# A change to a kernel

A Trainium2 kernel in raw Bass. Each change is traced through the code before it is run; then its result is given, and at the end why.

## The inputs

From the reference program:

~~~python
D_MODEL = 1024
BATCH = 1
SEQ = 1024
DEPTH = 2
DEC_BATCH = 8
DEC_SEQ = 8
PAST_LEN = 8192
PAGE_SIZE = 128
GLA_HEADS = 4
GLA_DK = 32
GLA_DV = 64
GLA_WIDTH = GLA_HEADS * GLA_DV
GLA_LOWRANK = 16
GLA_GATE_TAU = 16.0
GLA_CHUNK = 32
LRU_WIDTH = 256
LRU_BLOCKS = 4
LRU_BLOCK_W = LRU_WIDTH // LRU_BLOCKS
CONV_WIDTH = 4
LRU_C = 8.0
MLA_HEADS = 8
MLA_NOPE = 64
MLA_ROPE = 32
MLA_V = 64
MLA_WIDTH = MLA_HEADS * MLA_V
MLA_Q_LORA = 256
MLA_KV_LORA = 128
ROPE_THETA = 10000.0
ATTN_Q_BLOCK = 128
MIX_WIDTH = GLA_WIDTH + LRU_WIDTH + MLA_WIDTH
D_FF = -(-8 * D_MODEL // (3 * 256)) * 256
DEEPNORM_ALPHA = (2.0 * DEPTH) ** 0.25
DEEPNORM_BETA = (8.0 * DEPTH) ** -0.25
IN_SIZES = (GLA_HEADS * GLA_DK, GLA_HEADS * GLA_DK, GLA_WIDTH, GLA_WIDTH, GLA_LOWRANK,
            LRU_WIDTH, LRU_WIDTH, MLA_Q_LORA, MLA_KV_LORA, MLA_ROPE)
IN_COLS = sum(IN_SIZES)
kernel_name = 'hybrid_gla_rglru_mla_deepnorm_adaln_step'
~~~

The reference program's inputs, by name, type and shape:

~~~text
x_prompt: float32 [1, 1024, 1024]
x_sample: float32 [8, 8, 1024]
c_prompt: float32 [1, 1024]
c_sample: float32 [8, 1024]
state_gla: float32 [2, 8, 4, 32, 64]
state_lru: float32 [2, 8, 256]
state_conv: float32 [2, 8, 3, 256]
cache_ckv: float32 [2, 640, 128, 128]
cache_krope: float32 [2, 640, 128, 32]
page_table: int32 [8, 64]
ln_in_g: float32 [1024]
ln_in_b: float32 [1024]
w_ada: float32 [2, 1024, 6144]
b_ada: float32 [2, 6144]
w_in: float32 [2, 1024, 1712]
gla_w_gate: float32 [2, 16, 128]
gla_b_gate: float32 [2, 128]
gla_norm_g: float32 [2, 64]
lru_conv_w: float32 [2, 4, 256]
lru_conv_b: float32 [2, 256]
lru_w_a: float32 [2, 4, 64, 64]
lru_b_a: float32 [2, 256]
lru_w_x: float32 [2, 4, 64, 64]
lru_b_x: float32 [2, 256]
lru_lambda: float32 [2, 256]
mla_q_norm_g: float32 [2, 256]
mla_w_uq: float32 [2, 256, 8, 96]
mla_kv_norm_g: float32 [2, 128]
mla_w_uk: float32 [2, 128, 8, 64]
mla_w_uv: float32 [2, 128, 8, 64]
w_out: float32 [2, 1024, 1024]
ln1_g: float32 [2, 1024]
ln1_b: float32 [2, 1024]
ffn_w_gu: float32 [2, 1024, 5632]
ffn_w_down: float32 [2, 2816, 1024]
ln2_g: float32 [2, 1024]
ln2_b: float32 [2, 1024]
~~~

## The kernel

This version passes the check below. Parts that the changes do not touch are left out, as marked.

~~~python
from contextlib import ExitStack
import numpy as np
import concourse.bass as bass
from concourse import mybir
F32 = mybir.dt.float32
BF16 = mybir.dt.bfloat16
F32R = mybir.dt.float32r
I32 = mybir.dt.int32
ALU = mybir.AluOpType
ACT = mybir.ActivationFunctionType
AX = mybir.AxisListType
P = 128
# ... lines 13 to 18 stand in the diff
T = TP + TS
NBLK = 9
SMP = NBLK - 1
GROUPS = [(0, 384), (384, 384), (768, 320)]
PAST, PAGE = 8192, 128
H_GLA, DK, DV = 4, 32, 64
LOWRANK = 16
TAU = 16.0
GC = 32
# ... lines 28 to 41 left out
CA = 512
CB = LOWRANK + QL + L + ROPE
B_DQ, B_KV, B_KR = LOWRANK, LOWRANK + QL, LOWRANK + QL + L
Q_ADA, Q_LN1G, Q_LN1B, Q_LN2G, Q_LN2B = 0, 48, 56, 64, 72
# ... lines 46 to 52 stand in the diff
    return P if blk < SMP else TS
def constants(n_phys):
    c = np.zeros((P, C_N), np.float32)
# ... lines 56 to 59 left out
        same = t[:, None] // ch == t[None, :] // ch
# ... lines 61 to 79 left out
    for b in range(NBLK):
        n = rows(b)
        c[:n, C_RT + b * 32:C_RT + b * 32 + HALF] = cos[b * P:b * P + n]
        c[:n, C_RT + b * 32 + HALF:C_RT + b * 32 + 32] = sin[b * P:b * P + n]
    c[64:96, C_RC:C_RC + T] = np.concatenate([cos.T, cos.T])
# ... lines 85 to 90 stand in the diff
def build(nc, a, out, n_phys):
    ctx = ExitStack()
    with ctx:
        base0 = -(-nc.sbuf_base // 64) * 64
        def at(name, off, shape, dt=F32):
            return nc.alloc_sbuf_tensor_at(name, shape, dt, offset=base0 + off)[:]
        o_xt, o_ht, o_c = 0, KD * T * 4, 2 * KD * T * 4
        XT = at("xT", o_xt, [P, KD, T])
        HT = at("hT", o_ht, [P, KD, T])
        CST = at("consts", o_c, [P, C_N])
# ... lines 101 to 104 left out
        CTT = at("cT", o, [P, KD, 9]); o += up(KD * 36)
        ADA = at("adaT", o, [P, 48, 9]); o += up(48 * 36)
        PRM = at("params", o, [P, Q_N]); o += up(Q_N * 4)
# ... lines 108 to 115 left out
        TMPF = at("ffn_sample_tmp", o, [P, 2, TS]); o += up(2 * TS * 4)
# ... lines 117 to 126 left out
        TOKA = at("gv_gg", o, [P, NBLK, CA]); o += up(NBLK * CA * 4)
# ... lines 128 to 130 left out
        end = nc.sbuf_usable_end - base0
# ... lines 132 to 136 left out
        PSUM = ctx.enter_context(nc.psum_tensor("psum", [P, 8, 512], F32))
        def bank(i, n=1):
            return PSUM[:, i:i + n, :].rearrange("p b x -> p (b x)")
# ... lines 140 to 143 left out
        def sem(name):
            s = held[-1].enter_context(nc.semaphore(name))
            taken.append(s.num)
            return s
# ... lines 148 to 171 left out
        def bc(ap, n):
            return ap.unsqueeze(len(ap.shape)).to_broadcast(list(ap.shape) + [n])
# ... lines 174 to 212 left out
        def ln_back(g_col, b_col, src, name, modulate=None):
# ... lines 214 to 240 left out
                def _(act):
                    ln_rows(None, None, act, src, tr, st, sq, nm, None)
                    act.wait_ge(xd, 1)
                    back(act, 0, lambda o, i, s, b: act.activation(o, i, ACT.Identity, bias=b, scale=s))
                    if modulate is not None:
                        act.wait_ge(ed, len(gg) // 2)
                        act.wait_ge(ea, len(gg) // 2)
                        for c in range(0, KD, 2):
                            modulate_prompt(act, c, *modulate)
# ... lines 250 to 279 left out
        def residual(eng, lk, done, tmp, ps, c, n, gate):
            t0, w = GROUPS[n]
            wp = min(t0 + w, TP) - t0
            ins = eng.scalar_tensor_tensor(XT[:, c, t0:t0 + wp], ps[:, 0:wp], ADA[:, gate + c, 0:1],
                                           XT[:, c, t0:t0 + wp], ALU.mult, ALU.add)
            if wp < w:
                tmp = tmp[:, c % 2, :]
                lk(eng.tensor_tensor(tmp.rearrange("p (b t) -> p b t", b=SB),
                                     ps[:, wp:w].rearrange("p (b t) -> p b t", b=SB),
                                     bc(ADA[:, gate + c, 1:9], ST), ALU.mult))
                ins = eng.tensor_tensor(XT[:, c, TP:T], XT[:, c, TP:T], tmp, ALU.add)
            ins.then_inc(done, 1)
        def three_passes(pe, o, wh, wl, xh, xl, first, last):
            wh, wl, xh, xl = (v.bitcast(F32R) for v in (wh, wl, xh, xl))
# ... lines 294 to 346 stand in the diff
            items = [("T", m, n) for m in range(6) for n in range(3)]
            items += [("A", b, 0) for b in range(NBLK)] + [("B", b, 0) for b in range(NBLK)]
            s_wi, s_p = [sem(f"w_in_{x}_in") for x in "012345AB"], sem("params_in")
            with nc.Block() as block:
                @block.sync
                def _(sp):
                    for m in range(6):
                        sp.dma_start(WT[:, :, m * P:m * P + P], of("w_in_T")[:, :, m * P:m * P + P]).then_inc(s_wi[m], 16)
                    sp.dma_start(WA, of("w_in_A")).then_inc(s_wi[6], 16)
# ... lines 356 to 361 stand in the diff
                        if kind == "T" and n == 0:
                            pe.wait_ge(s_wi[i], 16)
# ... lines 364 to 409 left out
                def _(act):
                    read(act, 0)
                @block.vector
                def _(dve):
                    read(dve, 1)
                @block.gpsimd
                def _(pool):
                    pool.memset(LXP[:, :, 0:3], 0.0)
        o = r2
        XC = at("xc", o, [P, 2, T]); o += up(2 * T * 4)
# ... lines 420 to 423 left out
        WLRU = at("w_lru", o, [P, 2, 2, P]); o += up(4 * P * 4)
# ... lines 425 to 431 left out
        def stage_lru():
            s_in, s_st, s_out = sem("lru_weights_in"), sem("conv_state_placed"), sem("lru_stored")
            s_xc, s_g, s_r, s_sp, s_l, s_e = (sem(x) for x in (
# ... lines 435 to 446 stand in the diff
                    sp.wait_ge(s_out, 32)
                @block.gpsimd
                def _(pool):
                    pool.wait_ge(s_in, 48)
# ... lines 451 to 459 left out
                    for c in range(2):
                        pool.wait_ge(s_r, 4 * (c + 1) + 2 * (c + 1))
# ... lines 462 to 478 stand in the diff
                    lk = chain(act, "lru_act")
                    lk(act.activation(SPL[:, 0, :], PRM[:, Q_LAM:Q_LAM + 2], ACT.Abs))
# ... lines 481 to 490 stand in the diff
                        act.wait_ge(s_l, c + 1)
                        act.activation(LA[:, c], LR[:, c], ACT.Exp, scale=-1.0).then_inc(s_e, 1)
                        act.wait_ge(s_e, 2 * c + 1)
                        act.activation(LR[:, c], LR[:, c], ACT.Tanh).then_inc(s_e, 1)
                    for c in range(2):
                        act.wait_ge(s_f, c + 1)
                        act.activation(LF[:, c], LF[:, c], ACT.Sqrt).then_inc(s_sq, 1)
                    act.activation(LG[:, 0], LG[:, 0], ACT.Gelu_apprx_tanh).then_inc(s_ge, 1)
                    act.activation(LG[:, 1], LG[:, 1], ACT.Gelu_apprx_tanh).then_inc(s_ge, 1)
# ... lines 500 to 505 stand in the diff
                    lk(dve.tensor_scalar(SP8, SP8, LRU_C, None, ALU.mult))
# ... lines 507 to 551 left out
        GB = at("log_forget", o, [P, NBLK, P]); o += up(NBLK * P * 4)
        GX = at("gla_tmp", o, [P, NBLK, H_GLA * DV]); o += up(NBLK * 256 * 4)
        OG = at("gla_o", o, [P, NBLK, H_GLA * DV]); o += up(NBLK * 256 * 4)
        EX = at("gla_exps", o, [P, 5, P]); o += up(5 * P * 4)
        EG = at("gla_chunk_decay", o, [P, 2, 8]); o += up(64)
        QB = at("gla_q_blocks", o, [P, H_GLA, P]); o += up(512 * 4)
        KP = at("gla_k_prime", o, [P, P]); o += up(512)
        Q2 = at("gla_q_inter", o, [P, P]); o += up(512)
        K2 = at("gla_k_inter", o, [P, P]); o += up(512)
# ... lines 561 to 563 left out
        UM = at("gla_update", o, [P, 2, 256]); o += up(2048)
        Q2M = at("gla_q_by_seq", o, [P, SB, TS]); o += up(SB * TS * 4)
        K2M = at("gla_k_by_seq", o, [TS, SB, P]); o += up(SB * P * 4)
# ... lines 567 to 571 left out
        assert o <= end, (o, end)
        def stage_gla():
# ... lines 574 to 584 stand in the diff
                    sp.dma_start(WG, of("gla_w_gate")).then_inc(s_in, 16)
                    sp.dma_start(BG, of("gla_b_gate")).then_inc(s_in, 16)
                    sp.dma_start(GN, of("gla_norm_g").partition_broadcast(P)).then_inc(s_in, 16)
                    sp.wait_ge(s_z, 2)
# ... lines 589 to 594 stand in the diff
                        sp.dma_start(of("gla_prompt")[b, :], SR[b, 0, DV * h:DV * h + DV]).then_inc(s_out, 16)
                        sp.dma_start(of("gla_sample")[b], SS0[b, :, DV * h:DV * h + DV]).then_inc(s_out, 16)
                    sp.wait_ge(s_out, 2 * H_GLA * 16)
                @block.gpsimd
                def _(pool):
                    lk = chain(pool, "gla_pool")
                    pool.memset(QB, 0.0).then_inc(s_z, 1)
                    pool.wait_ge(s_z, 1)
                    pool.memset(SS0, 0.0).then_inc(s_z, 1)
                    pool.wait_ge(s_z, 2)
                    lk(pool.memset(SR[:, 0, :], 0.0))
                    lk(pool.memset(GB[TS:P, SMP, :], 0.0))
                    lk(pool.memset(TOKA[TS:P, SMP, :], 0.0))
                    pool.memset(OG[TS:P, SMP, :], 0.0).then_inc(s_z, 1)
# ... lines 609 to 611 left out
                def _(pe):
                    pe.wait_ge(s_in, 48)
                    for blk in range(NBLK):
                        n = rows(blk)
                        if blk >= 2:
                            pe.wait_ge(s_gc, blk - 1)
# ... lines 618 to 624 stand in the diff
                    for blk in range(NBLK):
                        n, nch = rows(blk), chunks(blk)
                        cg, cl = (C_GP, C_LP) if blk < SMP else (C_GS, C_LS)
                        t0 = blk * P
                        if blk:
                            pe.wait_ge(s_f, blk)
                        pe.matmul(bank(0)[:, 0:2 * n + nch], GB[0:n, blk, :], CST[0:n, cg:cg + 2 * n + nch],
# ... lines 632 to 648 stand in the diff
                        for h in range(H_GLA):
# ... lines 650 to 655 stand in the diff
                                b = slice(GC * c, GC * c + GC)
                                ins = pe.matmul(bank(3)[b, 256:512], Q2[:, b], SR[:, c, :], start=False,
                                                stop=True, skip_group_check=True)
                        else:
                            pe.wait_ge(s_k2, 1)
                            for c in range(nch):
                                ins = pe.matmul(bank(3)[0:n, 256:512], Q2M[:, c, :], SS0[:, c, :], start=False,
# ... lines 663 to 680 stand in the diff
                    lk = chain(act, "gla_act")
                    for blk in range(NBLK):
                        n = rows(blk)
                        act.wait_ge(s_gt, blk + 1)
                        act.copy(GLT[:, blk % 2, 0:n], bank(blk % 2)[0:LOWRANK, 0:n]).then_inc(s_gc, 1)
                    act.wait_ge(s_gp, NBLK)
# ... lines 687 to 693 stand in the diff
                    act.activation(GX[:, :, 0:P], GX[:, :, 0:P], ACT.Ln, bias=1.0).then_inc(s_a, 1)
                    for blk in range(NBLK):
                        n, nch = rows(blk), chunks(blk)
                        if blk:
                            act.wait_ge(s_f, blk)
                        if blk >= 2:
                            act.wait_ge(s_s, blk - 1)
                        act.wait_ge(s_cum, blk + 1)
                        act.activation(EX[:, 2, 0:n], bank(0)[:, n:2 * n], ACT.Exp)
                        act.activation(EG[:, blk % 2, 0:nch], bank(0)[:, 2 * n:2 * n + nch], ACT.Exp)
                        act.activation(EX[0:n, 3, :], bank(1)[0:n, 0:P], ACT.Exp).then_inc(s_e, 1)
# ... lines 705 to 710 stand in the diff
                    for c in range(2):
# ... lines 712 to 718 stand in the diff
                    dve.wait_ge(s_a, 1)
# ... lines 720 to 726 stand in the diff
                    dve.wait_ge(s_in, 48)
                    dve.wait_ge(s_si, 64)
                    dve.wait_ge(s_z, 3)
                    for blk in range(NBLK):
                        n, nch = rows(blk), chunks(blk)
# ... lines 732 to 745 left out
                        if blk == SMP:
                            dve.tensor_tensor(Q2M, Q2[:, 0:n].unsqueeze(1).to_broadcast([P, SB, TS]),
                                              CST[:, C_CS:C_CS + 512].rearrange("p (b t) -> p b t", b=SB), ALU.mult)
                            for b in range(SB):
# ... lines 750 to 756 stand in the diff
                                          ALU.mult).then_inc(s_am, 1)
                        if blk < SMP:
                            dve.wait_ge(s_u, blk + 1)
                            if blk:
# ... lines 761 to 767 stand in the diff
                                                               ALU.mult, ALU.add)
                                if c < nch - 1:
                                    lk(ins)
                            ins.then_inc(s_s, 1)
                            dve.wait_ge(s_s, blk + 1)
                        dve.wait_ge(s_o, blk + 1)
                        lk(dve.tensor_copy(OG[0:n, blk, :], bank(3)[0:n, 0:256]))
                        dve.tensor_tensor(OG[0:n, blk, :], OG[0:n, blk, :], bank(3)[0:n, 256:512],
                                          ALU.add).then_inc(s_oc, 1)
                        if blk == SMP:
# ... lines 778 to 784 stand in the diff
                    dve.wait_ge(s_oc, NBLK)
                    lk(dve.tensor_tensor(GX, OG, OG, ALU.mult))
                    dve.tensor_reduce(GS, GX.rearrange("p b (h v) -> p (b h) v", h=H_GLA), AX.X,
                                      ALU.add).then_inc(s_n, 1)
                    dve.wait_ge(s_sg, 1)
                    lk(dve.reciprocal(GS, GS))
                    o4 = OG.rearrange("p b (h v) -> p (b h) v", h=H_GLA)
                    lk(dve.tensor_tensor(o4, o4, bc(GS, DV), ALU.mult))
# ... lines 793 to 798 stand in the diff
        CKS = at("ckv_sample", o, [TS, P]); o += up(512)
# ... lines 800 to 1394 left out
                def _(sp):
                    sp.dma_start(WO, of("w_out")).then_inc(s_w, 16)
                @block.tensor
                def _(pe):
                    pe.wait_ge(s_w, 16)
                    for g, (c, n) in enumerate(gg):
                        t0, w = GROUPS[n]
                        if g >= 8:
                            pe.wait_ge(s_ev, g - 7)
                        for k in range(KD):
                            ins = pe.matmul(bank(g % 8)[:, 0:w], WO[:, k, c * P:c * P + P], HT[:, k, t0:t0 + w],
                                            start=(k == 0), stop=(k == KD - 1))
                        ins.then_inc(s_mm, 1)
                @block.vector
                def _(dve):
                    lk = chain(dve, "out_dve")
                    for g, (c, n) in enumerate(gg):
                        dve.wait_ge(s_mm, g + 1)
                        residual(dve, lk, s_ev, TMPR, bank(g % 8), c, n, M_G1)
        PARTS = [(0, 6), (6, 12), (12, 17), (17, NF)]
        NKU = 6
        NSW = 3
        o = r1
        HH = at("h_hi", o, [P, KD, T]); o += up(KD * T * 4)
        HL = at("h_lo", o_ht, [P, KD, T])
        UH = at("ffn_act_hi", o, [P, NKU, T]); o += up(NKU * T * 4)
# ... lines 1421 to 1427 stand in the diff
            s_w = [sem(f"w_ffn_{i}_in") for i in range(NSW)]
# ... lines 1429 to 1435 stand in the diff
                    pieces += [("g", f, f0, KD), ("u", f, f0, KD)]
                pieces += [("d", c, f0, f1 - f0) for c in range(KD)]
# ... lines 1438 to 1440 left out
            seen, number = {"g": 0, "u": 0, "d": 0}, []
# ... lines 1442 to 1445 left out
            with nc.Block() as block:
                @block.sync
                def _(sp):
                    for i, (kind, c, f0, nk) in enumerate(pieces):
                        if i >= NSW:
                            sp.wait_ge(s_mm, 3 * (i - NSW + 1))
                        if kind == "d":
                            src = a["w_down"][bass.ds(layer[0], 1), c, :, f0:f0 + nk]
                        else:
# ... lines 1455 to 1474 stand in the diff
                        for k in range(nk):
                            if g == 0:
# ... lines 1477 to 1493 stand in the diff
                    for g, (i, n) in enumerate(gg):
# ... lines 1495 to 1498 left out
                def _(act):
                    def split(i):
                        nk = pieces[i][3]
                        act.wait_ge(s_w[i % NSW], 16 * (i // NSW + 1))
                        act.copy(WHI[:, i % NSW, 0:nk].bitcast(F32R), WRAW[:, i % NSW, 0:nk]).then_inc(s_wh, 1)
                    def group(g, i, n):
                        kind, f, f0, _ = pieces[i]
                        t0, w = GROUPS[n]
                        if kind == "g":
# ... lines 1508 to 1514 stand in the diff
                                     UT[:, f - f0, t0:t0 + w]).then_inc(s_uh, 1)
                    for k in range(KD):
                        act.copy(HH[:, k].bitcast(F32R), HT[:, k]).then_inc(s_hh, 1)
                    order(split, group)
                @block.vector
                def _(dve):
# ... lines 1521 to 1532 left out
                    def group(g, i, n):
                        kind, c, f0, _ = pieces[i]
                        t0, w = GROUPS[n]
# ... lines 1536 to 1542 stand in the diff
                            if n == 2:
                                rest(c, f0, 2)
                        elif kind == "d":
                            dve.wait_ge(s_mm, g + 1)
# ... lines 1547 to 1560 stand in the diff
        with nc.Block() as block:
            @block.sync
            def _(sp):
                sp.dma_start(CST, a["consts"]).then_inc(s_c, 16)
                sp.dma_start(CROW, a["c_rows"]).then_inc(s_c, 16)
                sp.dma_start(IBASE, a["idx_base"]).then_inc(s_c, 16)
                sp.dma_start(PT, a["page_of"]).then_inc(s_c, 16)
                sp.dma_start(Z[:, 0:SMP, :], a["x_prompt"].rearrange("(b p) d -> p b d", p=P)).then_inc(s_c, 16)
                sp.dma_start(Z[0:TS, SMP, :], a["x_sample"]).then_inc(s_c, 16)
                sp.dma_start(PRM[:, Q_LN1G:Q_LN1G + 16], a["ln_in"]).then_inc(s_c, 16)
                sp.wait_ge(s_c, 7 * 16)
            @block.scalar
            def _(act):
                act.wait_ge(s_c, 7 * 16)
                act.activation(SROW, CROW, ACT.Silu).then_inc(s_cv, 1)
            @block.tensor
            def _(pe):
                pe.wait_ge(s_cv, 1)
                for c in range(KD):
                    ins = pe.transpose(bank(0)[:, c * 9:c * 9 + 9], SROW[:, c * P:c * P + P],
                                       CST[0:9, C_ID:C_ID + 9])
                ins.then_inc(s_cv, 1)
# ... lines 1583 to 1612 left out
            def _(pe):
                for blk in range(NBLK):
                    n = rows(blk)
                    if blk >= 4:
                        pe.wait_ge(s_yc, blk - 3)
                    for c in range(KD):
                        ins = pe.transpose(bank(2 * (blk % 4), 2)[0:n, c * P:c * P + P],
                                           XT[:, c, blk * P:blk * P + n], ident)
                    ins.then_inc(s_y, 1)
            @block.scalar
            def _(act):
                for blk in range(NBLK):
                    n = rows(blk)
                    act.wait_ge(s_y, blk + 1)
                    act.mul(Z[0:n, blk, :], bank(2 * (blk % 4), 2)[0:n, :], 1.0 / ALPHA).then_inc(s_yc, 1)
            @block.sync
            def _(sp):
                for blk in range(NBLK):
                    n = rows(blk)
                    sp.wait_ge(s_yc, blk + 1)
                    dst = out["y_prompt"][blk * P:blk * P + P, :] if blk < SMP else out["y_sample"]
                    sp.dma_start(dst, Z[0:n, blk, :]).then_inc(s_yo, 16)
                sp.wait_ge(s_yo, NBLK * 16)
# ... lines 1636 to 1649 left out
    params = np.concatenate(
        [np.roll(chunked(x["b_ada"], 48), -1, 0)] + [chunked(x[k], KD) for k in ("ln1_g", "ln1_b", "ln2_g", "ln2_b")]
        + [conv_w] + [chunked(x[k], 2) for k in ("lru_conv_b", "lru_b_a", "lru_b_x", "lru_lambda")], -1)
# ... lines 1653 to 1720 left out
~~~

## The check

Each version is built for the chip and then run in the instruction-level simulator with its race detector on. The run must end, and the outputs must be finite and agree with the reference within bounds. A version can fail by a data race, a semaphore race, a deadlock, NaN or inf, wrong values, a read of memory that it has not written, or a refusal by the build. The simulator fills memory that was never written with NaN and refuses most reads of bytes that still belong to an earlier tile.

## Change 1, to the kernel above

~~~diff
--- before.py
+++ after.py
@@ -13,6 +13,7 @@
 D = 1024
 KD = D // P
 DEPTH = 2
+assert DEPTH == 2
 TP = 1024
 SB, ST = 8, 8
 TS = SB * ST
@@ -46,7 +47,7 @@
 Q_CW, Q_CB, Q_BA, Q_BX, Q_LAM, Q_N = 80, 88, 90, 92, 94, 96
 M_SH1, M_SC1, M_G1, M_SH2, M_SC2, M_G2 = 0, 8, 16, 24, 32, 40
 C_ID, C_GP, C_LP, C_MP, C_GS, C_LS, C_MS, C_BD = 0, 128, 388, 516, 644, 780, 844, 908
-C_CM, C_ONE, C_SM, C_RT, C_RC, C_CS, C_RM, C_N = 1164, 1292, 1420, 1932, 2220, 3308, 3820, 3828
+C_CM, C_ONE, C_SM, C_RT, C_RC, C_CS, C_RM, C_SEL, C_N = 1164, 1292, 1420, 1932, 2220, 3308, 3820, 3828, 3837
 def up(n):
     return -(-n // 32) * 32
 def rows(blk):
@@ -85,6 +86,7 @@
     c[96:128, C_RC:C_RC + T] = np.concatenate([-sin.T, sin.T])
     c[:, C_CS:C_CS + 512] = (np.arange(512)[None, :] // TS == np.arange(512)[None, :] % TS // ST)
     c[:TS, C_RM:C_RM + SB] = ks[:, None] // ST == np.arange(SB)[None, :]
+    c[:, C_SEL:C_SEL + 9] = i[:, None] % 32 == np.arange(9)[None, :]
     half = (i % 2)[:, None]
     base = np.concatenate([half * NCH + np.arange(NCH)[None, :], half], 1).astype(np.float32)
     return c, base
@@ -294,53 +296,92 @@
             pe.matmul(o, wh, xh, start=first, stop=False)
             pe.matmul(o, wh, xl, start=False, stop=False)
             return pe.matmul(o, wl, xh, start=False, stop=last)
-        def ada_vectors(eng, done, ps):
-            eng.tensor_tensor(ADA, ps[:, 0:48 * 9].rearrange("p (m n) -> p m n", n=9),
-                              bc(PRM[:, Q_ADA:Q_ADA + 48], 9), ALU.add).then_inc(done, 1)
+        def ada_vectors(eng, done, ps, n_m):
+            eng.tensor_tensor(ADA[:, 0:n_m], ps[:, 0:n_m * 9].rearrange("p (m n) -> p m n", n=9),
+                              bc(PRM[:, Q_ADA:Q_ADA + n_m], 9), ALU.add).then_inc(done, 1)
             eng.wait_ge(done, 1)
-            for m in (M_SC1, M_SC2):
+            for m in (M_SC1, M_SC2)[0:1 if n_m <= M_SC2 else 2]:
                 eng.tensor_scalar(ADA[:, m:m + 8, :], ADA[:, m:m + 8, :], 1.0, 1.0 / ALPHA, ALU.add,
                                   ALU.mult).then_inc(done, 1)
-        def of(name):
+        def of(name, at=None):
             v = a[name] if name in a else out[name]
             names = "abcdefg"[:len(v.shape) - 1]
-            return v[bass.ds(layer[0], 1)].rearrange(f"o {' '.join(names)} -> (o {names[0]}) {' '.join(names[1:])}")
+            return v[bass.ds(layer[0] if at is None else at, 1)].rearrange(f"o {' '.join(names)} -> (o {names[0]}) {' '.join(names[1:])}")
         layer = [None]
-        NAR = 4
+        NA1 = 4
         o = r1 + up(NBLK * D * 4)
-        WADA = at("w_ada_ring", o, [P, NAR, 4, KD, P])
-        assert o + NAR * 4 * KD * P * 4 <= end
+        WADA = at("w_ada_first", o, [P, NA1, 4, KD, P]); o += NA1 * 4 * KD * P * 4
+        AV1 = at("ada_rows_first", o, [P, NA1, 512]); o += NA1 * 512 * 4
+        assert o <= end
+        def ada_quarter(pe, acc, src, k):
+            j = k % 4
+            return pe.matmul(acc[32 * j:32 * j + 9], CTT[:, k, :], src, start=(k < 4), stop=(k >= 4))
         def stage_ada():
-            s_w = [sem(f"w_ada_{i}_in") for i in range(NAR)]
-            s_p, s_done, s_add = sem("ada_params_in"), sem("ada_piece_done"), sem("ada_ready")
+            s_w = [sem(f"w_ada_{i}_in") for i in range(NA1)]
+            s_p, s_z, s_acc, s_row = sem("ada_params_in"), sem("ada_banks_zero"), sem("ada_rows_in_psum"), sem("ada_rows_kept")
+            s_done, s_add = sem("ada_turned"), sem("ada_ready")
             def load(eng, par):
-                for j in range(par, 12, 2):
-                    if j >= NAR:
-                        eng.wait_ge(s_done, j - NAR + 1)
-                    eng.dma_start(WADA[:, j % NAR], a["w_ada"][DEPTH - 1, 4 * j:4 * j + 4].rearrange(
-                        "m p k n -> p m k n")).then_inc(s_w[j % NAR], 16)
+                for j in range(par, NA1, 2):
+                    eng.dma_start(WADA[:, j], a["w_ada"][DEPTH - 1, 4 * j:4 * j + 4].rearrange(
+                        "m p k n -> p m k n")).then_inc(s_w[j], 16)
             with nc.Block() as block:
                 @block.sync
                 def _(sp):
+                    load(sp, 0)
                     sp.dma_start(PRM[:, Q_ADA:Q_ADA + 48], a["params"][DEPTH - 1, :, Q_ADA:Q_ADA + 48]).then_inc(s_p, 16)
-                    load(sp, 0)
                 @block.scalar
                 def _(act):
                     load(act, 1)
+                    for j in range(NA1):
+                        act.wait_ge(s_acc, j + 1)
+                        act.copy(AV1[:, j], bank(j)).then_inc(s_row, 1)
                 @block.tensor
                 def _(pe):
-                    for j in range(12):
-                        pe.wait_ge(s_w[j % NAR], 16 * (j // NAR + 1))
+                    pe.wait_ge(s_z, 1)
+                    for j in range(NA1):
+                        pe.wait_ge(s_w[j], 16)
+                        for k in range(KD):
+                            ins = ada_quarter(pe, bank(j).rearrange("p (m n) -> p m n", m=4), WADA[:, j, :, k, :], k)
+                        ins.then_inc(s_acc, 1)
+                    for j in range(NA1):
+                        pe.wait_ge(s_row, j + 1)
                         for m in range(4 * j, 4 * j + 4):
-                            for k in range(KD):
-                                ins = pe.matmul(bank(0)[:, m * 9:m * 9 + 9], WADA[:, j % NAR, m % 4, k, :],
-                                                CTT[:, k, :], start=(k == 0), stop=(k == KD - 1))
-                        ins.then_inc(s_done, 1)
+                            ins = pe.matmul(bank(4)[:, m * 9:m * 9 + 9], AV1[:, j, (m % 4) * P:(m % 4) * P + P],
+                                            CST[:, C_SEL:C_SEL + 9], start=True, stop=True)
+                    ins.then_inc(s_done, 1)
                 @block.vector
                 def _(dve):
+                    dve.memset(bank(0, NA1), 0.0).then_inc(s_z, 1)
                     dve.wait_ge(s_p, 16)
-                    dve.wait_ge(s_done, 12)
-                    ada_vectors(dve, s_add, bank(0))
+                    dve.wait_ge(s_done, 1)
+                    ada_vectors(dve, s_add, bank(4), 4 * NA1)
+        WAN = at("w_ada_pair", o_ht + 4 * T * 4, [P, 2, 2, KD, P])
+        AEV = at("ada_rows", (end - 1024) // 32 * 32, [P, 256])
+        ADA_LRU, ADA_PAIRS = 6, 24
+        def ada_row(m):
+            return None if m < M_G1 else DEPTH - 1 - layer[0]
+        def ada_load(eng, pairs, s_aw, s_aa):
+            for q, p in enumerate(pairs):
+                if q >= 2:
+                    eng.wait_ge(s_aa, q - 1)
+                eng.dma_start(WAN[:, q % 2], of("w_ada", ada_row(2 * p))[2 * p:2 * p + 2].rearrange(
+                    "m p k n -> p m k n")).then_inc(s_aw[q % 2], 16)
+        def ada_turn(pe, p):
+            for m in (2 * p, 2 * p + 1):
+                ins = pe.matmul(bank(7)[:, m * 9:m * 9 + 9], AEV[:, (m % 2) * P:(m % 2) * P + P],
+                                CST[:, C_SEL:C_SEL + 9], start=True, stop=True)
+            return ins
+        def ada_pair(pe, pairs, q, s_aw, s_ac, s_aa):
+            if q:
+                pe.wait_ge(s_ac, q)
+                ada_turn(pe, pairs[q - 1])
+            pe.wait_ge(s_aw[q % 2], 16 * (q // 2 + 1))
+            for k in range(KD):
+                ins = ada_quarter(pe, bank(6)[:, 0:256].rearrange("p (m n) -> p m n", m=2), WAN[:, q % 2, :, k, :], k)
+            ins.then_inc(s_aa, 1)
+        def ada_keep(act, q, s_aa, s_ac):
+            act.wait_ge(s_aa, q + 1)
+            act.copy(AEV, bank(6)[:, 0:256]).then_inc(s_ac, 1)
         def stage_in():
             s_mm = sem("in_group_done")
             s_ev = (sem("in_read_act"), sem("in_read_dve"))
@@ -356,6 +397,9 @@
                     sp.dma_start(WB, of("w_in_B")).then_inc(s_wi[7], 16)
                     sp.dma_start(PRM, of("params")).then_inc(s_p, 16)
                     sp.wait_ge(s_p, 16)
+                    sp.dma_start(PRM[:, Q_ADA + M_G1:Q_ADA + 48],
+                                 of("params", ada_row(M_G1))[:, Q_ADA + M_G1:Q_ADA + 48]).then_inc(s_p, 16)
+                    sp.wait_ge(s_p, 32)
                 @block.tensor
                 def _(pe):
                     for g, (kind, i, n) in enumerate(items):
@@ -435,12 +479,16 @@
                 "xc_ready", "lru_gate_in_psum", "lru_sigmoid_done", "softplus_done", "decay_log", "decay_exp"))
             s_f, s_sq, s_ix, s_h, s_ge, s_hn = (sem(x) for x in (
                 "lru_factor", "lru_root", "lru_ix", "lru_h", "lru_gelu", "lru_last"))
+            s_aw = [sem("w_ada_pair_0_in"), sem("w_ada_pair_1_in")]
+            s_az, s_aa, s_ac, s_at = sem("ada_bank_zero"), sem("ada_rows_in_psum"), sem("ada_rows_kept"), sem("ada_turned")
+            pairs = range(0, ADA_LRU)
             with nc.Block() as block:
                 @block.sync
                 def _(sp):
                     sp.dma_start(WLRU, of("w_lru")).then_inc(s_in, 16)
                     sp.dma_start(CVS, of("conv_state")).then_inc(s_in, 16)
                     sp.dma_start(H0, of("lru_state")).then_inc(s_in, 16)
+                    ada_load(sp, pairs, s_aw, s_aa)
                     sp.wait_ge(s_hn, 2)
                     sp.dma_start(of("conv_out"), CVO).then_inc(s_out, 16)
                     sp.dma_start(of("lru_out"), HN).then_inc(s_out, 16)
@@ -462,17 +510,22 @@
                         pool.tensor_tensor(LI[:, c], LI[:, c], XC[:, c], ALU.mult).then_inc(s_ix, 1)
                 @block.tensor
                 def _(pe):
-                    pe.wait_ge(s_in, 48)
+                    pe.wait_ge(s_az, 1)
                     g = 0
                     for c in range(2):
+                        for q in range(c * ADA_LRU // 2, (c + 1) * ADA_LRU // 2):
+                            ada_pair(pe, pairs, q, s_aw, s_ac, s_aa)
+                        pe.wait_ge(s_in, 48)
                         pe.wait_ge(s_xc, c + 1)
                         for w in range(2):
                             for t0, n in GROUPS:
-                                if g >= 8:
-                                    pe.wait_ge(s_r, g - 7)
-                                pe.matmul(bank(g % 8)[:, 0:n], WLRU[:, w, c, :], XC[:, c, t0:t0 + n],
+                                if g >= 6:
+                                    pe.wait_ge(s_r, g - 5)
+                                pe.matmul(bank(g % 6)[:, 0:n], WLRU[:, w, c, :], XC[:, c, t0:t0 + n],
                                           start=True, stop=True).then_inc(s_g, 1)
                                 g += 1
+                    pe.wait_ge(s_ac, ADA_LRU)
+                    ada_turn(pe, pairs[-1]).then_inc(s_at, 1)
                 @block.scalar
                 def _(act):
                     g = 0
@@ -481,10 +534,12 @@
                     lk(act.activation(SPL[:, 0, :], SPL[:, 0, :], ACT.Exp, scale=-1.0))
                     act.activation(SPL[:, 1, :], SPL[:, 0, :], ACT.Ln, bias=1.0).then_inc(s_sp, 1)
                     for c in range(2):
+                        for q in range(c * ADA_LRU // 2, (c + 1) * ADA_LRU // 2):
+                            ada_keep(act, q, s_aa, s_ac)
                         for dst, b in ((LR, Q_BA), (LI, Q_BX)):
                             for t0, n in GROUPS:
                                 act.wait_ge(s_g, g + 1)
-                                act.activation(dst[:, c, t0:t0 + n], bank(g % 8)[:, 0:n], ACT.Sigmoid,
+                                act.activation(dst[:, c, t0:t0 + n], bank(g % 6)[:, 0:n], ACT.Sigmoid,
                                                bias=PRM[:, b + c:b + c + 1]).then_inc(s_r, 1)
                                 g += 1
                     for c in range(2):
@@ -500,6 +555,7 @@
                 @block.vector
                 def _(dve):
                     lk = chain(dve, "lru_dve")
+                    dve.memset(bank(6), 0.0).then_inc(s_az, 1)
                     dve.wait_ge(s_sp, 1)
                     lk(dve.tensor_scalar(SP8, PRM[:, Q_LAM:Q_LAM + 2], -1.0, 0.0, ALU.mult, ALU.max))
                     lk(dve.tensor_tensor(SP8, SP8, SPL[:, 1, :], ALU.add))
@@ -574,11 +630,15 @@
             s_in, s_si, s_out, s_z = sem("gla_in"), sem("gla_states_in"), sem("gla_stored"), sem("gla_zeroed")
             s_gt, s_gc, s_gp, s_a, s_ab = (sem(x) for x in (
                 "glrT_in_psum", "glrT_copied", "gate_in_psum", "gate_abs_ln", "log_forget_ready"))
-            s_cum, s_cl, s_e, s_f, s_at, s_am, s_o, s_u, s_s = (sem(x) for x in (
+            s_cum, s_cl, s_e, s_f, s_at_, s_am, s_o, s_u, s_s = (sem(x) for x in (
                 "cumulated", "clamped", "gla_exp", "gla_factors", "attn_in_psum", "attn_masked",
                 "gla_o_in_psum", "update_in_psum", "state_ready"))
             s_oc, s_k2, s_n, s_sg, s_og, s_t, s_tc = (sem(x) for x in (
                 "gla_o_copied", "sample_factors", "gla_rms_sum", "gla_silu", "gla_gated", "gla_turned", "gla_turn_read"))
+            s_aw = [sem("w_ada_pair_0_in"), sem("w_ada_pair_1_in")]
+            s_aa, s_ac, s_at, s_av = sem("ada_rows_in_psum"), sem("ada_rows_kept"), sem("ada_turned"), sem("ada_ready")
+            pairs = range(ADA_LRU, ADA_PAIRS)
+            UB = (4, 5, 2)
             with nc.Block() as block:
                 @block.sync
                 def _(sp):
@@ -589,6 +649,7 @@
                     for h in range(H_GLA):
                         sp.dma_start(SS0[DK * h:DK * h + DK, :, DV * h:DV * h + DV],
                                      of("gla_state")[DK * h:DK * h + DK]).then_inc(s_si, 16)
+                    ada_load(sp, pairs, s_aw, s_aa)
                     sp.wait_ge(s_s, SMP + SB)
                     for h in range(H_GLA):
                         b = slice(DK * h, DK * h + DK)
@@ -618,7 +679,7 @@
                         pe.transpose(bank(blk % 2)[0:LOWRANK, 0:n], TOKB[0:n, blk, 0:LOWRANK],
                                      CST[0:n, C_ID:C_ID + n]).then_inc(s_gt, 1)
                         pe.wait_ge(s_gc, blk + 1)
-                        o_ = bank(4 + blk // 4)[0:n, (blk % 4) * P:(blk % 4) * P + P]
+                        o_ = bank(2 + blk // 4)[0:n, (blk % 4) * P:(blk % 4) * P + P]
                         pe.matmul(o_, GLT[:, blk % 2, 0:n], WG, start=True, stop=False)
                         pe.matmul(o_, CST[0:1, C_ONE:C_ONE + n], BG, start=False, stop=True).then_inc(s_gp, 1)
                     pe.wait_ge(s_ab, 1)
@@ -632,17 +693,22 @@
                                   start=True, stop=True)
                         pe.matmul(bank(1)[0:n, 0:P], CST[0:n, cl:cl + n], GB[0:n, blk, :], start=True, stop=True)
                         pe.transpose(bank(1)[0:n, P:2 * P], GKT[:, t0:t0 + n], ident).then_inc(s_cum, 1)
+                        ada_pair(pe, pairs, 2 * blk, s_aw, s_ac, s_aa)
                         pe.wait_ge(s_f, blk + 1)
-                        pe.matmul(bank(2)[0:n, 0:H_GLA * n].rearrange("s (h t) -> s h t", h=H_GLA), KP[:, 0:n],
-                                  QB[:, :, 0:n], start=True, stop=True).then_inc(s_at, 1)
                         if blk:
                             pe.wait_ge(s_s, blk)
+                        def update(c):
+                            b = slice(GC * c, GC * c + GC)
+                            return pe.matmul(bank(4 + c % 2)[:, 256 * (c // 2):256 * (c // 2) + 256], K2[b, :],
+                                             TOKA[b, blk, 0:256], start=True, stop=True)
                         if blk < SMP:
-                            for c in range(nch):
-                                b = slice(GC * c, GC * c + GC)
-                                ins = pe.matmul(bank(4 + c)[:, 0:256], K2[b, :], TOKA[b, blk, 0:256],
-                                                start=True, stop=True)
-                            ins.then_inc(s_u, 1)
+                            update(0)
+                            update(1)
+                        pe.matmul(bank(2)[0:n, 0:H_GLA * n].rearrange("s (h t) -> s h t", h=H_GLA), KP[:, 0:n],
+                                  QB[:, :, 0:n], start=True, stop=True).then_inc(s_at_, 1)
+                        if blk < SMP:
+                            update(2)
+                            update(3).then_inc(s_u, 1)
                         pe.wait_ge(s_am, blk + 1)
                         if blk:
                             pe.wait_ge(s_oc, blk)
@@ -650,6 +716,7 @@
                             pe.matmul(bank(3)[0:n, DV * h:DV * h + DV], AM[0:n, h, 0:n],
                                       TOKA[0:n, blk, DV * h:DV * h + DV], start=(h == 0), stop=True,
                                       skip_group_check=True)
+                        ada_pair(pe, pairs, 2 * blk + 1, s_aw, s_ac, s_aa)
                         if blk < SMP:
                             pe.wait_ge(s_s, blk + 1)
                             for c in range(nch):
@@ -663,18 +730,20 @@
                                                 stop=(c == nch - 1), skip_group_check=True)
                         ins.then_inc(s_o, 1)
                     for c in range(SB):
-                        if c >= 4:
-                            pe.wait_ge(s_s, SMP + 1 + c - 4)
-                        pe.matmul(bank(4 + c % 4)[:, 0:256], K2M[:, c, :], TOKA[0:TS, SMP, 0:256],
+                        if c >= 3:
+                            pe.wait_ge(s_s, SMP + 1 + c - 3)
+                        pe.matmul(bank(UB[c % 3])[:, 0:256], K2M[:, c, :], TOKA[0:TS, SMP, 0:256],
                                   start=True, stop=True).then_inc(s_u, 1)
+                    pe.wait_ge(s_ac, len(pairs))
+                    ada_turn(pe, pairs[-1]).then_inc(s_at, 1)
                     pe.wait_ge(s_og, 1)
                     for c in range(2):
                         for blk in range(NBLK):
                             g = c * NBLK + blk
                             n = rows(blk)
-                            if g >= 8:
-                                pe.wait_ge(s_tc, g - 7)
-                            pe.transpose(bank(g % 8)[:, 0:n], OG[0:n, blk, c * P:c * P + P],
+                            if g >= 6:
+                                pe.wait_ge(s_tc, g - 5)
+                            pe.transpose(bank(g % 6)[:, 0:n], OG[0:n, blk, c * P:c * P + P],
                                          CST[0:n, C_ID:C_ID + n]).then_inc(s_t, 1)
                 @block.scalar
                 def _(act):
@@ -687,7 +756,7 @@
                     act.wait_ge(s_z, 3)
                     for blk in range(NBLK):
                         n = rows(blk)
-                        act.activation(GX[0:n, blk, 0:P], bank(4 + blk // 4)[0:n, (blk % 4) * P:(blk % 4) * P + P],
+                        act.activation(GX[0:n, blk, 0:P], bank(2 + blk // 4)[0:n, (blk % 4) * P:(blk % 4) * P + P],
                                        ACT.Abs)
                     lk(act.copy(GX[TS:P, SMP, 0:P], GB[TS:P, SMP, :]))
                     lk(act.activation(GX[:, :, 0:P], GX[:, :, 0:P], ACT.Exp, scale=-1.0))
@@ -705,6 +774,8 @@
                         act.wait_ge(s_cl, blk + 1)
                         act.activation(EX[:, 1, 0:n], EX[:, 0, 0:n], ACT.Exp, scale=-1.0)
                         act.activation(EX[:, 4, 0:n], EX[:, 0, 0:n], ACT.Exp).then_inc(s_e, 1)
+                        ada_keep(act, 2 * blk, s_aa, s_ac)
+                        ada_keep(act, 2 * blk + 1, s_aa, s_ac)
                     act.wait_ge(s_n, 1)
                     act.activation(GS, GS, ACT.Sqrt, scale=1.0 / DV, bias=EPS[:, 1:2]).then_inc(s_sg, 1)
                     act.activation(TOKA[:, :, 256:512], TOKA[:, :, 256:512], ACT.Silu).then_inc(s_sg, 1)
@@ -712,7 +783,7 @@
                         for blk in range(NBLK):
                             g, n = c * NBLK + blk, rows(blk)
                             act.wait_ge(s_t, g + 1)
-                            act.copy(HT[:, c, blk * P:blk * P + n], bank(g % 8)[:, 0:n]).then_inc(s_tc, 1)
+                            act.copy(HT[:, c, blk * P:blk * P + n], bank(g % 6)[:, 0:n]).then_inc(s_tc, 1)
                 @block.vector
                 def _(dve):
                     lk = chain(dve, "gla_dve")
@@ -720,7 +791,7 @@
                     for blk in range(NBLK):
                         n = rows(blk)
                         ins = dve.scalar_tensor_tensor(
-                            GB[0:n, blk, :], bank(4 + blk // 4)[0:n, (blk % 4) * P:(blk % 4) * P + P], 0.0,
+                            GB[0:n, blk, :], bank(2 + blk // 4)[0:n, (blk % 4) * P:(blk % 4) * P + P], 0.0,
                             GX[0:n, blk, 0:P], ALU.min, ALU.subtract)
                     ins.then_inc(s_ab, 1)
                     dve.wait_ge(s_ab, 1)
@@ -750,7 +821,7 @@
                                 ins = dve.tensor_scalar(K2M[:, b, :], K2[0:TS, :],
                                                         CST[0:TS, C_RM + b:C_RM + b + 1], None, ALU.mult)
                             ins.then_inc(s_k2, 1)
-                        dve.wait_ge(s_at, blk + 1)
+                        dve.wait_ge(s_at_, blk + 1)
                         dve.tensor_tensor(AM[0:n, :, 0:n],
                                           bank(2)[0:n, 0:H_GLA * n].rearrange("s (h t) -> s h t", h=H_GLA),
                                           CST[0:n, cm:cm + n].unsqueeze(1).to_broadcast([n, H_GLA, n]),
@@ -761,7 +832,7 @@
                                 dve.wait_ge(s_o, blk)
                                 lk(dve.tensor_copy(SR[:, 0, :], SR[:, 4, :]))
                             for c in range(nch):
-                                lk(dve.tensor_tensor(UM[:, c % 2, :], bank(4 + c)[:, 0:256],
+                                lk(dve.tensor_tensor(UM[:, c % 2, :], bank(4 + c % 2)[:, 256 * (c // 2):256 * (c // 2) + 256],
                                                      CST[:, C_BD:C_BD + 256], ALU.mult))
                                 ins = dve.scalar_tensor_tensor(SR[:, c + 1, :], SR[:, c, :],
                                                                EG[:, blk % 2, c:c + 1], UM[:, c % 2, :],
@@ -778,7 +849,7 @@
                             lk(dve.tensor_copy(SR[:, 0, :], SR[:, 4, :]))
                             for c in range(nch):
                                 dve.wait_ge(s_u, SMP + c + 1)
-                                lk(dve.tensor_tensor(UM[:, c % 2, :], bank(4 + c % 4)[:, 0:256],
+                                lk(dve.tensor_tensor(UM[:, c % 2, :], bank(UB[c % 3])[:, 0:256],
                                                      CST[:, C_BD:C_BD + 256], ALU.mult))
                                 dve.scalar_tensor_tensor(SS0[:, c, :], SS0[:, c, :], EG[:, blk % 2, c:c + 1],
                                                          UM[:, c % 2, :], ALU.mult, ALU.add).then_inc(s_s, 1)
@@ -793,6 +864,8 @@
                     lk(dve.tensor_tensor(o4, o4, GN.unsqueeze(1).to_broadcast([P, NBLK * H_GLA, DV]), ALU.mult))
                     dve.wait_ge(s_sg, 2)
                     dve.tensor_tensor(OG, OG, TOKA[:, :, 256:512], ALU.mult).then_inc(s_og, 1)
+                    dve.wait_ge(s_at, 1)
+                    ada_vectors(dve, s_av, bank(7), 48)
         o = r1
         QLAT = at("q_latT", o, [P, SB, H, ST]); o += up(TS * H * 4)
         QRB = at("q_rope_blocks", o, [P, SB, 4, H, ST]); o += up(SB * 4 * 64 * 4)
@@ -1421,7 +1494,6 @@
         UT, UL = at("ffn_act", o, [P, NKU, T]), at("ffn_act_lo", o, [P, NKU, T]); o += up(NKU * T * 4)
         WRAW, WLO = at("w_ffn", o, [P, NSW, KD, P]), at("w_ffn_lo", o, [P, NSW, KD, P]); o += up(NSW * KD * P * 4)
         WHI = at("w_ffn_hi", o, [P, NSW, KD, P]); o += up(NSW * KD * P * 4)
-        WAN = at("w_ada_next", o, [P, KD, P]); o += up(KD * P * 4)
         assert o <= end, (o, end)
         SGT = at("silu_tmp", o_small, [P, 3, 384])
         def stage_ffn():
@@ -1429,7 +1501,6 @@
             s_wh, s_wl, s_hh, s_hl = (sem(x) for x in ("w_ffn_rounded", "w_ffn_split", "h_rounded", "h_split"))
             s_mm, s_sl, s_um, s_uh, s_ul, s_dv = (sem(x) for x in (
                 "ffn_group_in_psum", "silu_done", "u_product", "u_rounded", "u_split", "down_added"))
-            s_aw, s_ad, s_ab = sem("w_ada_next_in"), sem("ada_next_piece_done"), sem("ada_next_biased")
             pieces = []
             for f0, f1 in PARTS:
                 for f in range(f0, f1):
@@ -1455,20 +1526,13 @@
                             src = a["w_gu"][bass.ds(layer[0], 1), 2 * c + (kind == "u")]
                         sp.dma_start(WRAW[:, i % NSW, 0:nk], src.rearrange("o p k n -> (o p) k n")).then_inc(
                             s_w[i % NSW], 16)
-                @block.gpsimd
-                def _(pool):
-                    for m in range(48):
-                        if m:
-                            pool.wait_ge(s_ad, m)
-                        pool.dma_start(WAN, a["w_ada"][bass.ds(layer[0], 1), m].rearrange(
-                            "o p k n -> (o p) k n")).then_inc(s_aw, 16)
                 @block.tensor
                 def _(pe):
                     for g, (i, n) in enumerate(gg):
                         kind, c, f0, nk = pieces[i]
                         t0, w = GROUPS[n]
-                        if g >= 7:
-                            pe.wait_ge(*number[g - 7])
+                        if g >= 8:
+                            pe.wait_ge(*number[g - 8])
                         if n == 0:
                             pe.wait_ge(s_wl, i + 1)
                         xh, xl = (UH, UL) if kind == "d" else (HH, HL)
@@ -1477,17 +1541,9 @@
                                 pe.wait_ge(s_hl, k + 1)
                             if kind == "d" and c == 0:
                                 pe.wait_ge(s_ul, 3 * (f0 + k) + n + 1)
-                            ins = three_passes(pe, bank(g % 7)[:, 0:w], WHI[:, i % NSW, k, :], WLO[:, i % NSW, k, :],
+                            ins = three_passes(pe, bank(g % 8)[:, 0:w], WHI[:, i % NSW, k, :], WLO[:, i % NSW, k, :],
                                                xh[:, k, t0:t0 + w], xl[:, k, t0:t0 + w], k == 0, k == nk - 1)
                         ins.then_inc(s_mm, 1)
-                        if n == 2:
-                            m = i - 4
-                            if 0 <= m < 48:
-                                pe.wait_ge(s_aw, 16 * (m + 1))
-                                for k in range(KD):
-                                    ins = pe.matmul(bank(7)[:, m * 9:m * 9 + 9], WAN[:, k, :], CTT[:, k, :],
-                                                    start=(k == 0), stop=(k == KD - 1))
-                                ins.then_inc(s_ad, 1)
                 def order(split, group):
                     split(0)
                     split(1)
@@ -1508,7 +1564,7 @@
                             act.wait_ge(s_mm, g + 1)
                             if f:
                                 act.wait_ge(s_um, 3 * (f - 1) + n + 1)
-                            act.activation(SGT[:, n, 0:w], bank(g % 7)[:, 0:w], ACT.Silu).then_inc(s_sl, 1)
+                            act.activation(SGT[:, n, 0:w], bank(g % 8)[:, 0:w], ACT.Silu).then_inc(s_sl, 1)
                         elif kind == "u":
                             act.wait_ge(s_um, 3 * f + n + 1)
                             act.copy(UH[:, f - f0, t0:t0 + w].bitcast(F32R),
@@ -1536,7 +1592,7 @@
                         if kind == "u":
                             dve.wait_ge(s_mm, g + 1)
                             dve.wait_ge(s_sl, 3 * c + n + 1)
-                            dve.tensor_tensor(UT[:, c - f0, t0:t0 + w], SGT[:, n, 0:w], bank(g % 7)[:, 0:w],
+                            dve.tensor_tensor(UT[:, c - f0, t0:t0 + w], SGT[:, n, 0:w], bank(g % 8)[:, 0:w],
                                               ALU.mult).then_inc(s_um, 1)
                             if n:
                                 rest(c, f0, n - 1)
@@ -1547,14 +1603,11 @@
                             before = number[g][1] - 1 - 24
                             if before >= 0:
                                 dve.wait_ge(s_dv, before + 1)
-                            residual(dve, lk, s_dv, TMPF, bank(g % 7), c, n, M_G2)
+                            residual(dve, lk, s_dv, TMPF, bank(g % 8), c, n, M_G2)
                     for k in range(KD):
                         dve.wait_ge(s_hh, k + 1)
                         dve.tensor_tensor(HL[:, k].bitcast(F32R), HT[:, k], HH[:, k], ALU.subtract).then_inc(s_hl, 1)
                     order(split, group)
-                    dve.wait_ge(s_ad, 48)
-                    dve.wait_ge(s_dv, number[-1][1])
-                    ada_vectors(dve, s_ab, bank(7))
         s_c, s_cv, s_prep = sem("consts_in"), sem("c_vectors"), sem("prepared")
         CROW = at("c_rows", r2, [9, D])
         SROW = at("silu_rows", r2 + D * 4, [9, D])
~~~

### Trace

1. Hunks in order.
- `assert DEPTH == 2`; `C_SEL` = 3828, `C_N` = 3837; selector `c[p, C_SEL+n] = (p % 32 == n)`.
- `ada_vectors` gets `n_m`; `of` gets `at`.
- `stage_ada`: `WADA` with 4 pieces, new `AV1`, `ada_quarter` writes 9 rows at partition `32*j`; banks 0–3 zeroed, bank 4 turned; only m 0..15.
- New `WAN` at `o_ht + 4*T*4`, `AEV` at `(end - 1024)//32*32`; helpers `ada_load`, `ada_turn` (bank 7), `ada_pair` (bank 6), `ada_keep`; semaphores `s_aw`, `s_aa`, `s_ac`, `s_at`, `s_az`, `s_av`.
- `stage_in`: second DMA into `PRM[:, 16:48]` after `s_p` 16.
- `stage_lru`: pairs 0..5, gate banks `g % 6`, `memset(bank(6))`.
- `stage_gla`: pairs 6..23, gate banks 2–4, `update(c)` on banks 4 and 5, `UB`, transposes `g % 6`, `ada_vectors` on bank 7.
- `stage_ffn`: ada stream removed, banks `g % 8`.

2. `stage_ada`. `ada_quarter` for k 0..3 uses `start=True` on quadrants 0..3 and k 4..7 accumulates there. The Trainium skill, PSUM — Partial Sum Buffer, states that a first matmul clears bits only in the quadrants it writes and leaves data, so the four groups are independent. Rows 9..31 of each quadrant keep the zero of `dve.memset(bank(0, NA1), 0.0)`, ordered by `pe.wait_ge(s_z, 1)`. The copy waits for `s_acc` j+1 and the turn for `s_row` j+1. The selector sums the four quadrants, giving the full sum over k. `n_m` = 16 ≤ `M_SC2` = 32 scales only `M_SC1` (8..16). Space: `WADA` is 65536 bytes as before and `AV1` adds 8192; the value of `end` and the lines that fix `r1` are left out, so the total cannot be formed.

3. Which layer's vectors. `b_ada` is rolled by -1, so row DEPTH-1 holds layer 0. `ada_row` gives row `layer` (next layer) for m < 16 and row `1 - layer` (this layer) for m ≥ 16. Both terms of the first modulation (m 0..15) are consumed before `stage_in`, and gates from m = 16 on are read after `stage_gla`. The bias DMA uses the same rows and follows `sp.wait_ge(s_p, 16)`, which orders the two writes to `PRM`.

4. `WAN` and `AEV`. `WAN` is 16384 bytes from HT chunk 4 (4352 bytes a chunk), so it ends inside chunk 7 (17408). `stage_gla` writes `HT[:, c]` for c 0, 1; the printed lines show no access to chunks 4–7 in these two stages. Whether the GLA buffers reach `AEV` depends on `end` and sizes that are left out.

5. `stage_lru` rings. `ada_load` reloads slot q%2 after `s_aa ≥ q-1`, meaning the matmuls of pair q-2 are complete. `ada_pair(q)` waits for `s_ac ≥ q` before overwriting bank 6. `ada_keep(q)` overwrites `AEV` after `s_aa ≥ q+1`, an increment on a matmul issued after `ada_turn(pairs[q-1])`, and matmuls complete in program order. Gates: g = 6 reuses bank 0 after `s_r ≥ 1`, and g = 11 reuses bank 5 after `s_r ≥ 6`. ACT runs keeps 0–2, gates 0–5, keeps 3–5, gates 6–11, the same order as PE, so no cycle forms. Bank 7 columns 0..107 are written here, 108..431 in `stage_gla`, and the prologue gates no longer use bank 6.

6. `stage_gla` prologue. Gate banks are 2, 3, 4 (blk 8 in bank 4), apart from the transposes in banks 0 and 1. Loop writes to them follow `pe.wait_ge(s_ab, 1)`.

7. `update(c)`. For c = 0..3 the operands are `K2[b]` and `TOKA[b, ...]` with b = 0:32, 32:64, 64:96, 96:128, so four row tiles. The old code sent them to banks 4, 5, 6, 7. Now c = 0 writes bank 4 columns 0:256, c = 1 bank 5 0:256, c = 2 bank 4 256:512, c = 3 bank 5 256:512, all on 128 partitions. Row tiles 0 and 2 share bank 4, and row tiles 1 and 3 share bank 5.

8. Does anything order `update(0)` before `update(2)`? The PE stream is `update(0)`, `update(1)`, the attention matmul, `update(2)`, `update(3).then_inc(s_u, 1)`. No wait stands between them, and `update(0)` and `update(1)` increment nothing. The attention matmul increments `s_at_`, on which only DVE waits. The Trainium skill, PSUM — Partial Sum Buffer, says different row tiles may not access one bank at the same time, software must synchronise them, and disjoint columns still collide. The attention matmul has K = 128 (`KP[:, 0:n]`) and occupies all rows. The Trainium skill, TensorE: Matmul & The Clock Gate, gives matmuls in-order start and end, with concurrency between distinct row groups. A full-array matmul in between therefore plausibly separates the pair in time on the chip, but it is no semaphore. From blk 0 on, the two writes into bank 4 from different row tiles have only queue order between them, which is the case the rule excludes.

9. Readers of banks 4 and 5. DVE reads after `dve.wait_ge(s_u, blk + 1)`, with matching columns. The next block's updates follow `pe.wait_ge(s_s, blk)`. Each update is a single start/stop group, so a cleared written-bit loses no data.

10. Moved attention matmul. It now follows `s_s ≥ blk`, which DVE raises in block blk-1, so there is no cycle. Bank 2 reuse is covered by `s_f ≥ blk+1`, raised by DVE after the previous mask read.

11. Ada pairs in the loop. ACT runs `ada_keep(2*blk+1)` at the end of block blk. It needs `s_aa ≥ 2*blk+2`, which PE raises after `s_am ≥ blk+1`; DVE reaches that from `s_e` of the same block, already raised. blk 8 gives q = 17 = `len(pairs)` - 1, and `s_ac` reaches 18. SP's later `sp.wait_ge(s_s, SMP + SB)` is not needed by any load.

12. Sample updates. Banks 4, 5, 2, 4, …; c = 3 waits for `s_s ≥ 9`, DVE's read of c = 0, and c = 7 for `s_s ≥ 13` (c = 4, bank 5). Bank 2 at c = 2 follows `s_am ≥ 9`. All use rows 0:64, one row tile. The final transposes use banks 0–5 with `s_tc ≥ g-5`, clear of DVE's bank 7 read after `s_at`.

13. `stage_ffn`. The wait `number[g - 8]` matches `bank(g % 8)`. The removed waits `s_aw`, `s_ad`, `s_ab` belonged to the removed stream, and the trailing `s_dv` wait guarded only the removed write to `ADA`.

14. Weighing. Semaphore counts, layer rows and ring waits all close. The one open place is step 8: `update(2)` and `update(3)` write banks 4 and 5 after `update(0)` and `update(1)` from other row tiles, with no semaphore between them, on every schedule from blk 0. The interposed full-row matmul may be accepted as a separator, which leaves real room for a pass. A space or overlap fault at `AV1` or `AEV` rests on unseen lines. The forecast is a PSUM bank conflict.

Verdict before the run: it fails with a data race (chance of passing: 42 in 100).

### Result

The version failed with a data race.

~~~text
PsumBankConflict: PSUM bank conflict (core 0): PE WRITE(psum) and the earlier PE WRITE(psum) both use PSUM bank 4, partitions 0-31, and nothing orders them: the earlier instruction is PE instruction #527 and engine PE is only synchronized with PE instructions through #518. PSUM collision: two Tensor Engine matmuls from different row tiles (stationary operands at SBUF partitions 0 and 64, tiling mode 32x128) write the same PSUM bank quadrant (partitions 0-127 and 0-127) without ordering. The PE array runs different row tiles of one tiling mode concurrently; on trn2 this is NRT error 1004 (PSUM_COLLISION) at 4 or more fp32 columns per matmul and silently wrong sums at 1-2 columns.
Prior Instruction I-1766 :  PE Matmult wait:S[gla_factors]>=1 out=[dt.float32@psum_set+2048:[[4096, 128], [1, 256]]] in=[dt.float32@gv_gg_72_set:[[4608, 32], [1, 256]], dt.float32@gla_k_inter_102_set:[[128, 32], [1, 128]]] start_tensor_calc=True stop_tensor_calc=True tile_size=(32, 128) tile_position=(0, 0) 
Current Instruction I-1769 :  PE Matmult out=[dt.float32@psum_set+2304:[[4096, 128], [1, 256]]] in=[dt.float32@gv_gg_72_set+294912:[[4608, 32], [1, 256]], dt.float32@gla_k_inter_102_set+8192:[[128, 32], [1, 128]]] start_tensor_calc=True stop_tensor_calc=True tile_size=(32, 128) tile_position=(64, 0) 
~~~

## Trying a fix

Step 8 found it. I-1766 is `update(0)` (#527, tile_position (0, 0)) and I-1769 is `update(2)` (tile_position (64, 0)); both write bank 4, while PE is synchronized only through #518. `update(1)` and `update(3)` repeat it in bank 5. Both need a completion wait before `update(2)`.

~~~diff
--- before.py
+++ after.py
@@ -708,4 +708,5 @@
                                   QB[:, :, 0:n], start=True, stop=True).then_inc(s_at_, 1)
                         if blk < SMP:
+                            pe.wait_ge(s_at_, blk + 1)
                             update(2)
                             update(3).then_inc(s_u, 1)
~~~

The attention matmul follows `update(0)` and `update(1)` and matmuls complete in order, so its count `blk + 1` in `s_at_` covers both before the second pair starts. It is already issued, so PE cannot deadlock there; later increments follow the wait. Bank sharing and moved banks stay. The remaining risk is a fault the first stop hid: an overlap at `AEV` or `WAN` in left-out lines, or wrong adaLN vectors. That risk is moderate, so a pass is likelier. Chance of passing: 77 in 100.

The patched version passed the check.

The run confirms that a PE wait on `s_at_` before `update(2)` ends the conflict in the simulator; the patched version was not run on a chip. The patch cures the fault and keeps the shared banks. It orders slightly more than needed: `update(2)` now also waits for the attention matmul, which writes bank 2 and is not a party to the conflict. An increment on `update(1)`, with a PE wait for it before `update(2)`, would also cover both earlier updates by in-order completion.

## Why change 1 failed

The rule that decides the case is in the Trainium skill, PSUM — Partial Sum Buffer: different row tiles may not access one PSUM bank at the same time, and software must order them. Disjoint columns do not help. Before the change, `bank(4 + c)` gave each of the four row tiles its own bank, so queue order on PE was enough.

On a chip an actual overlap at 256 columns raises error 1004. Whether the 128-row attention matmul between the two already keeps them apart was not run.

The trace in hindsight. Steps 7 and 8 decided it, and they hold. The result settles the doubt of steps 8 and 14 for the check: the attention matmul in between does not by itself count as ordering, while a PE wait on its completion does. The patched version keeps `AV1`, `AEV` and `WAN` unchanged and passes, which closes the space and overlap doubts of steps 2 and 4 in the simulator; those steps rested on left-out lines (`r1`, buffer sizes). Step 10's claim that DVE raises `s_f`, and step 11's path from `s_e` to `s_am`, also rested on left-out lines.

To carry over. When a change folds matmul outputs into fewer PSUM banks, list each matmul's stationary start partition and its bank. Two row tiles of one tiling mode that now share a bank and quadrant need a PE wait that covers the earlier one's completion, or an explicit drain, even at disjoint columns and with another matmul issued between them.
